# A change to a kernel

A Trainium2 kernel in raw Bass. Each change is traced through the code before it is run; then its result is given, and at the end why.

## The inputs

From the reference program:

~~~python
D_MODEL = 1024
BATCH = 1
SEQ = 256
DEPTH = 1
DEC_BATCH = 8
DEC_SEQ = 1
PAST_LEN = 2048
PAGE_SIZE = 128
HG_HEADS = 8
HG_KEY = 128
HG_VAL = D_MODEL // HG_HEADS
HG_KW = HG_HEADS * HG_KEY
HG_VW = HG_HEADS * HG_VAL
HG_CHUNK = 32
POOL_WINDOWS = (2, 4, 8, 16)
POOL_GROUPS = 4
POOL_W = D_MODEL
POOL_GW = POOL_W // POOL_GROUPS
POOL_BUF = 15
N_EXPERTS = 32
TOP_K = 4
D_FF = D_MODEL
SWIGLU_LIMIT = 7.0
SWIGLU_ALPHA = 1.702
MOE_BLOCK = 128
PLE_DIM = 256
EPS = 1e-6
IN_COLS = 2 * HG_KW + 2 * HG_VW + POOL_W + 2 * D_MODEL
kernel_name = "hgrn2_pool_gated_moe_ple_step"
_drawn_inputs = setup_inputs
def setup_inputs(seed: int = 0) -> dict:
    key = jax.random.key(seed)
    ks = iter(jax.random.split(key, 32))
    def nrm(shape, scale):
        return scale * jax.random.normal(next(ks), shape, jnp.float32)
    def gain(shape):
        return 1.0 + nrm(shape, 0.05)
    return {
        "x_prompt": nrm((BATCH, SEQ, D_MODEL), 1.0),
        "x_sample": nrm((DEC_BATCH, DEC_SEQ, D_MODEL), 1.0),
        "p_prompt": nrm((DEPTH, BATCH, SEQ, PLE_DIM), 1.0),
        "p_sample": nrm((DEPTH, DEC_BATCH, DEC_SEQ, PLE_DIM), 1.0),
        "state_hgrn": nrm((DEPTH, DEC_BATCH, HG_HEADS, HG_KEY, HG_VAL), 0.5),
        "state_pool": nrm((DEPTH, DEC_BATCH, POOL_BUF, POOL_W), 1.0),
        "g_mix": gain((DEPTH, D_MODEL)),
        "w_in": nrm((DEPTH, D_MODEL, IN_COLS), D_MODEL ** -0.5),
        "hg_lb_logits": nrm((DEPTH + 1, HG_KW), 0.1),
        "hg_norm": gain((DEPTH, HG_VAL)),
        "w_pool": nrm((DEPTH, POOL_GROUPS, POOL_GW, POOL_GW), POOL_GW ** -0.5),
        "pool_scale": gain((DEPTH, POOL_W)),
        "w_out": nrm((DEPTH, D_MODEL, D_MODEL), D_MODEL ** -0.5),
        "g_ffn": gain((DEPTH, D_MODEL)),
        "w_router": nrm((DEPTH, D_MODEL, N_EXPERTS), D_MODEL ** -0.5),
        "b_router": nrm((DEPTH, N_EXPERTS), 0.01),
        "w_gate": nrm((DEPTH, N_EXPERTS, D_MODEL, D_FF), D_MODEL ** -0.5),
        "b_gate": nrm((DEPTH, N_EXPERTS, D_FF), 0.01),
        "w_up": nrm((DEPTH, N_EXPERTS, D_MODEL, D_FF), D_MODEL ** -0.5),
        "b_up": nrm((DEPTH, N_EXPERTS, D_FF), 0.01),
        "w_down": nrm((DEPTH, N_EXPERTS, D_FF, D_MODEL), D_FF ** -0.5),
        "b_down": nrm((DEPTH, N_EXPERTS, D_MODEL), 0.01),
        "g_ple": gain((DEPTH, D_MODEL)),
        "w_ple_gate": nrm((DEPTH, D_MODEL, D_MODEL), D_MODEL ** -0.5),
        "w_ple_proj": nrm((DEPTH, PLE_DIM, D_MODEL), PLE_DIM ** -0.5),
        "g_final": gain((D_MODEL,)),
    }
def setup_inputs(seed=0):
    import zlib
    import numpy as np
    out = dict(_drawn_inputs(seed))
    spreads = {}
    factors = {'b_gate': 8.0, 'b_up': 8.0, 'b_down': 8.0, 'g_ple': 7.31}
    for name, (base, spread) in spreads.items():
        noise = np.random.default_rng([zlib.crc32(name.encode()), seed]).standard_normal(out[name].shape)
        drawn = base * np.exp(spread * noise) if base else spread * noise
        out[name] = __import__('jax').numpy.asarray(drawn.astype(out[name].dtype))
    for name, factor in factors.items():
        out[name] = (out[name] * factor).astype(out[name].dtype)
    return out
~~~

## The kernel

This version passes the check below. Parts that the changes do not touch are left out, as marked.

~~~python
from contextlib import ExitStack
import numpy as np
import concourse.bass as bass
from concourse import mybir
F32 = mybir.dt.float32
I32 = mybir.dt.int32
U32 = mybir.dt.uint32
ALU = mybir.AluOpType
ACT = mybir.ActivationFunctionType
AX_X = mybir.AxisListType.X
P = 128
D = 1024
SEQ = 256
NS = 8
T = SEQ + NS
TS = (P, P, NS)
NT = len(TS)
ORD = (2, 0, 1)
KD = D // P
H = 8
CH = 32
# ... lines 22 to 24 left out
NE = 32
TOPK = 4
CAP = 64
NBLK = -(-T // CAP)
# ... lines 29 to 33 left out
HALF = 512
PLE = 256
GRAN = 2048
NGRAN = 3 * D * D // (P * GRAN)
RING = 16
PAIRS = NE // 2
# ... lines 40 to 45 left out
def bank_jobs():
    jobs = []
# ... lines 48 to 78 left out
    jobs += [(("x1", 0, 0), 7, "v"), (("x1", 0, 1), 0, "v")]
    jobs += [(("xq", 2, 0), 1, "v"), (("xq", 0, 0), 2, "v"), (("xq", 0, 1), 5, "v")]
# ... lines 81 to 97 stand in the diff
          w_up, b_up, w_down, b_down, g_ple, w_ple_gate, w_ple_proj, g_final,
          y_prompt, y_sample, new_hgrn_prompt, new_pool_prompt, new_hgrn_sample, new_pool_sample):
    jobs = bank_jobs()
    order = {name: n for n, (name, _, _) in enumerate(jobs)}
    drainer = {name: e for name, _, e in jobs}
    drain_count, before = {}, {}
    seen, last = {"a": 0, "v": 0}, {}
    for name, bank, e in jobs:
        seen[e] += 1
        drain_count[name] = seen[e]
        before[name] = last.get(bank)
        last[bank] = name
    with ExitStack() as ctx:
        def sem(name):
            return ctx.enter_context(nc.semaphore(name))
        arena = ctx.enter_context(nc.sbuf_tensor("arena", [P, 53208], F32))
        bank = [ctx.enter_context(nc.psum_tensor(f"bank{n}", [P, HALF], F32)) for n in range(8)]
        at = [0]
        def take(floats):
            at[0] += floats
            assert at[0] <= 53208, at[0]
            return at[0] - floats
        def view(start, floats, rows=P):
            return arena[0:rows, start:start + floats]
        R = take(NGRAN * GRAN)
        X = take(3 * D)
        HT = take(KD * T)
        HG = take(5 * KD * T)
        V = take(3 * D)
# ... lines 127 to 130 left out
        ident = view(take(P), P)
# ... lines 132 to 135 left out
        BAND = take(4 * (144 + P))
# ... lines 137 to 149 left out
        br_b = view(take(NE), NE)
        gple = view(take(KD), KD)
        gmix = view(take(KD), KD)
        gffn = view(take(KD), KD)
        power = view(take(1), 1)
# ... lines 155 to 161 stand in the diff
        qk = view(take(8), 8, NS)
        def rows3(start):
            return view(start, 3 * D).rearrange("p (t d) -> p t d", t=3)
        def heads(start):
            return view(start, KD * T).rearrange("p (k t) -> p k t", k=KD)
# ... lines 167 to 201 left out
        wproj = view(V + D, 2048).rearrange("p (k n) -> p k n", k=2)
        bias_gu = view(V, HALF)
        bias_dd = view(V + HALF, HALF)
        xT_e = view(G12, D)
        y_sb = sig_sb = view(G12 + D, D)
        g_sb = actT = view(TMP, D)
        u_sb = act_sb = view(G0, D)
        comb = view(BAND, T)
# ... lines 210 to 221 left out
        lg, msk, wdn = (small(NE) for _ in range(3))
        hit = small(TOPK * NE).rearrange("p t (k e) -> p t k e", k=TOPK)
# ... lines 224 to 237 stand in the diff
        filled = sem("bank_filled")
# ... lines 239 to 243 left out
        s_x = [sem(f"x_tile{t}_loaded") for t in range(NT)]
        s_w = [sem(f"w_in_slot{n}_loaded") for n in range(NSLOT)]
        names = ("gmix pscale gffnr lbin hgn br wr wpool s0 wout bufrows bias bdown wproj gple gfin ptok").split()
        ld = {n: sem(f"{n}_loaded") for n in names}
# ... lines 248 to 275 left out
        s_half = [sem(f"first_half_of_last_piece{n}_loaded") for n in range(2)]
# ... lines 277 to 285 stand in the diff
        s_up = sem("up_sums_ready")
# ... lines 287 to 291 left out
        s_xe = sem("expert_input_ready")
        s_cT = sem("combine_matrix_in_psum")
        s_c = sem("combine_matrix_ready")
        s_aT = sem("activation_transposed")
# ... lines 296 to 303 stand in the diff
        s_h2l = sem("normalised_rows_of_last_tile_ready")
        s_early = {n: sem(f"early_piece{n}_loaded") for n in early}
# ... lines 306 to 312 stand in the diff
        s_sqf = sem("final_squares_summed")
# ... lines 314 to 320 left out
        def fill_done(ins, name):
            ins.then_inc(filled, 1)
        def wait_filled(eng, name):
            eng.wait_ge(filled, order[name] + 1)
        def wait_drained(eng, name):
            eng.wait_ge(drained[drainer[name]], drain_count[name])
        def drain_done(ins, name):
            ins.then_inc(drained[drainer[name]], 1)
        def job_bank(name):
            return bank[jobs[order[name]][1]]
        def lanes(t):
            return slice(0, TS[t])
        def toks(t):
            return slice(t * P, t * P + TS[t])
        def halves(h):
            return slice(h * HALF, (h + 1) * HALF)
        def pieces(t):
            return range(2 if t < 2 else 4)
        def cols(t, n):
            return halves(n) if t < 2 else slice(n * 256, (n + 1) * 256)
        def piece(name):
            _, t, n = name
            return job_bank(name)[:, :] if t < 2 else job_bank(name)[32 * n:32 * n + NS, 0:256]
# ... lines 344 to 351 left out
        def turned_bank(name, dst, copy):
# ... lines 353 to 355 left out
            src = job_bank(name)[:, 0:(ks_.stop - ks_.start) * n].rearrange("p (k t) -> p k t", t=n)
# ... lines 357 to 361 left out
        def _(sp):
# ... lines 363 to 427 left out
            for j in range(2):
                for one in range(2):
                    at_ = 2 * NGRAN * PER - 2 + one
                    sp.wait_ge(s_used, 2 * NGRAN * (PAIRS - PER) + at_ + 3)
                    done = s_gr[at_ % RING] if j else s_half[one]
# ... lines 433 to 443 left out
        def _(pool):
# ... lines 445 to 501 left out
            pool.dma_start(bufrows[0:NS * BUF], rows_of).then_inc(ld["bufrows"], 16)
# ... lines 503 to 507 left out
            pool.dma_start(ptok[:, 0:2, :], p_prompt[0, 0].rearrange("(t p) d -> p t d", p=P)).then_inc(ld["ptok"], 16)
            pool.dma_start(ptok[0:NS, 2, :], p_sample[0, :, 0, :]).then_inc(ld["ptok"], 16)
            wait_filled(pool, ("ypT", KD - 1))
            for r in range(4):
                rows = slice(r * NE, (r + 1) * NE)
                pool.dma_start(bias_gu[rows], (b_gate, b_up)[r // 2][0][:, halves(r % 2)]).then_inc(ld["bias"], 16)
                pool.dma_start(bias_dd[rows], b_down[0][:, halves(r % 2)]).then_inc(ld["bdown"], 16)
# ... lines 515 to 517 left out
            for r in range(4):
                rows = slice(r * NE, (r + 1) * NE)
                step(pool.tensor_copy(esel[rows].rearrange("p (e c) -> p e c", e=2),
                                      ident[rows, r * NE:r * NE + 2].unsqueeze(2).to_broadcast([NE, 2, CAP])))
            for r in range(4):
                rows = slice(r * NE, (r + 1) * NE)
                step(pool.tensor_copy(eis[rows, 0:NBLK * NE].rearrange("p (b e) -> p b e", e=NE),
# ... lines 525 to 532 stand in the diff
                for t, first, n, parts_ in ((0, 12, 1, 2), (2, 14, 3, 1), (1, 16, 4, 3)):
                    s = stat[lanes(t), first:first + 1]
                    pool.wait_ge(s_sqf, 6 * r1 + n)
                    step(pool.tensor_scalar(s, s, EPS, None, ALU.add))
                    for c in range(1, parts_):
                        more_ = stat[lanes(t), first + c:first + c + 1]
                        pool.wait_ge(s_sqf, 6 * r1 + n + c)
                        step(pool.tensor_tensor(more_, more_, s, ALU.add))
                        s = more_
                    pool.tensor_tensor(s, s, power[lanes(t)], ALU.pow).then_inc(s_fin, 1)
# ... lines 543 to 547 left out
        def _(pe):
            def begin(name):
                if before[name]:
                    wait_drained(pe, before[name])
# ... lines 552 to 799 left out
            def every_other(k):
                first = 2 * P * (k // 2) + k % 2
# ... lines 802 to 845 left out
            def rank(t, lhs, rows, s, start, stop):
                return pe.matmul(bank[4][rows, t * NE:(t + 1) * NE], lhs, msk[lanes(s), s, :], start=start, stop=stop,
                                 skip_group_check=True)
# ... lines 849 to 864 left out
            def turn_weights():
                pe.wait_ge(s_rt, 4)
                begin(("wT",))
                for t in range(NT):
                    for r in range(4):
# ... lines 870 to 890 stand in the diff
                    begin(("pT", k))
                    for t in range(NT):
                        ins = pe.transpose(job_bank(("pT", k))[:, toks(t)], ptok[lanes(t), t, k * P:(k + 1) * P],
                                           ident[lanes(t), lanes(t)])
                    fill_done(ins, ("pT", k))
            GATE, UP, AT, XG, Y, CT = bank[0:2], bank[2:4], bank[4:6], bank[6:8], bank[0:2], bank[7]
# ... lines 897 to 905 left out
            def gather_samples(halves_=range(2)):
                for k in range(4):
                    for c in halves_:
                        rows = slice(32 * c, 32 * c + NS)
# ... lines 910 to 913 left out
            def turn_half(out, src, c, signal=None):
                for j in range(4):
                    k = 4 * c + j
                    ins = pe.transpose(out[c][:, j * P:(j + 1) * P], src[:, every_other(k)], ident)
# ... lines 918 to 932 stand in the diff
                    for one in range(2):
# ... lines 934 to 944 left out
                def products(m, out, src, first, steps=range(4)):
                    for g in steps:
# ... lines 947 to 952 left out
                        if m == 0 and g == 2:
# ... lines 954 to 972 stand in the diff
                            for one in range(2):
# ... lines 974 to 993 left out
                def biases(rs, n_esel):
                    pe.wait_ge(s_esel, n_esel)
                    for r in rs:
                        rows = slice(r * NE, (r + 1) * NE)
                        pe.matmul((GATE + UP)[r][:, :], esel[rows], bias_gu[rows], start=True, stop=False,
                                  tile_position=(r * NE, 0))
                def next_gate_steps():
                    biases(range(2), i + 2)
                    for g in range(3):
                        if g != 1:
                            pe.wait_ge(s_xe, 2 * i + 3 + g // 2)
# ... lines 1005 to 1014 left out
                if opening:
                    for name in (("lg", 0), ("lg", 1), ("xq", 0, 0), ("x1", 1, 0)):
                        wait_drained(pe, name)
                    pe.wait_ge(ld["bias"], 64)
                    biases(range(4), i + 1)
# ... lines 1020 to 1047 stand in the diff
                for t in range(NT):
                    ins = pe.transpose(CT[:, toks(t)], ohw[lanes(t), t, :], ident[lanes(t), lanes(t)])
                ins.then_inc(s_cT, 1)
                products(2, Y, actT, True).then_inc(s_y, 1)
                pe.wait_ge(s_c, i + 1)
# ... lines 1053 to 1107 stand in the diff
                            if k == KD - 1:
                                fill_done(ins, ("pg" + r, t, n))
                def first_gate(ks):
# ... lines 1111 to 1120 stand in the diff
                                begin(name)
                            ins = pe.matmul(gate_piece(r, 0, half), xT[:, k, toks(0)],
                                            gran[k // 2][:, k % 2, gate_cols(0, half)],
# ... lines 1124 to 1141 stand in the diff
                gate(1, 1)
                gate(1, 2)
# ... lines 1144 to 1158 left out
            with pe.If(more > 0):
                pe.wait_ge(s_out, 64)
                pe.wait_ge(s_oh, PAIRS + 1)
                gather(range(KD))
                gather_samples()
                with pe.Fori(1, NBLK) as b:
                    with pe.Fori(0, PAIRS // PER) as q:
# ... lines 1166 to 1176 stand in the diff
            def copy_out(name, dst, src):
                wait_filled(act, name)
                drain_done(act.activation(dst, src, ACT.Copy), name)
            def turned(tag, dst, tiles=range(NT)):
# ... lines 1181 to 1186 left out
            def rms(s, n, done, lane=0):
                act.wait_ge(s_act, chain[0])
                act.activation(s, s, ACT.Sqrt, bias=eps[lane:lane + s.shape[0]], scale=1.0 / n).then_inc(done, 1)
            def sum_squares(src, dst, s):
                chain[0] += 1
                act.activation(dst, src, ACT.Square, accum_out=s).then_inc(s_act, 1)
            def squares(scratch, count, tiles=range(NT)):
                for t in tiles:
                    if count == 0:
                        act.wait_ge(s_x[t], 16)
                    else:
                        wait_drained(act, ("x1", t, pieces(t)[-1]))
# ... lines 1199 to 1218 left out
            for t in range(2):
                name = ("hT", t, 0)
                wait_filled(act, name)
                for k in range(4):
                    ins = act.activation(hT[:, k, toks(t)], job_bank(name)[:, k * P:(k + 1) * P], ACT.Copy,
                                         scale=gmix[:, k:k + 1])
# ... lines 1225 to 1308 left out
            def pool_gate(blocks):
                for c in blocks:
                    name = ("gbT", c)
                    wait_filled(act, name)
                    drain_done(act.activation(gbT[:, c, :], job_bank(name)[:, 0:T], ACT.Sigmoid), name)
# ... lines 1314 to 1320 left out
            act.activation(h2[32:32 + NS, 2, :], h2[0:NS, 2, :], ACT.Copy).then_inc(s_h2s, 1)
            squares(lambda t: h2[:, t, :], 1, (1,))
            act.wait_ge(s_rinv, 1)
            act.activation(h2[:, 1, :], x[:, 1, :], ACT.Copy, scale=stat[:, 5:6]).then_inc(s_h2l, 1)
# ... lines 1325 to 1327 left out
            def rows_in(i, c):
                act.wait_ge(s_xg, 2 * i + c + 1)
                for k in range(4 * c, 4 * c + 4):
# ... lines 1331 to 1339 stand in the diff
                act.wait_ge(s_gclip, i + 1)
                act.activation(sig_sb, g_sb, ACT.Sigmoid, scale=ALPHA).then_inc(s_gsig, 1)
                if second:
# ... lines 1343 to 1354 stand in the diff
                act.activation(comb, bank[7][:, 0:T], ACT.Copy).then_inc(s_c, 1)
                if last:
                    act.wait_ge(s_yh, 1)
                    act.activation(y_sb[:, halves(0)], bank[0][:, :], ACT.Copy).then_inc(s_yhs, 1)
                else:
                    act.wait_ge(s_y, i + 1)
                    act.activation(y_sb[:, halves(0)], bank[0][:, :], ACT.Copy).then_inc(s_ys, 1)
# ... lines 1362 to 1386 stand in the diff
                    w = gate_cols(t, n) if t < 2 else slice(0, D)
                    nth = 6 * (1 if r else 0) + (0, 3, 2)[t] + n
                    act.wait_ge(s_xfin, nth + 1)
                    if (t, n) == (0, 0):
                        act.wait_ge(s_sq3, first + 3)
                    else:
# ... lines 1393 to 1402 stand in the diff
                    gated(2, n)
# ... lines 1404 to 1414 left out
                act.activation(yout[:, 1, halves(0)], pgs[:, 1, halves(0)], ACT.Copy,
                               scale=stat[:, 18:19]).then_inc(s_yout_a, 1)
# ... lines 1417 to 1424 left out
            with act.If(more > 0):
                act.wait_ge(s_out, 64)
                rows_in(PAIRS, 0)
                rows_in(PAIRS, 1)
# ... lines 1429 to 1437 stand in the diff
            chain = [0]
# ... lines 1439 to 1442 left out
            def copy_out(name, dst, src):
                wait_filled(dve, name)
                drain_done(dve.tensor_copy(dst, src), name)
# ... lines 1446 to 1454 left out
            dve.tensor_reduce(stat[0:NS, 2:3], htok[0:NS, 2, :], AX_X, ALU.add).then_inc(s_sqs, 1)
            for t in range(NT):
# ... lines 1457 to 1459 left out
                dve.tensor_scalar(htok[lanes(t), t, :], x[lanes(t), t, :], s, None, ALU.mult).then_inc(s_rows, 1)
# ... lines 1461 to 1639 left out
            def add_to_x(tag, t, parts_=None):
                for n in parts_ or pieces(t):
                    name = (tag, t, n)
                    wait_filled(dve, name)
                    xs = x[lanes(t), t, cols(t, n)]
                    drain_done(dve.tensor_tensor(xs, piece(name), xs, ALU.add), name)
# ... lines 1646 to 1693 left out
            def logits(c, t):
                rows = slice(c, c + TS[t])
# ... lines 1696 to 1736 left out
            def first_rows_in(c):
                dve.wait_ge(s_xg, c + 1)
                dve.tensor_tensor(xT_e[:, halves(c)].rearrange("p (k c) -> p k c", k=4),
                                  bank[6 + c][:, :].rearrange("p (k c) -> p k c", k=4),
                                  gffn[:, 4 * c:4 * c + 4].unsqueeze(2).to_broadcast([P, 4, P]), ALU.mult).then_inc(s_xe, 1)
# ... lines 1742 to 1745 left out
            drain_done(dve.tensor_scalar(flag, stat[0:1, 16:17], CAP + 0.5, None, ALU.is_gt), ("rank",))
# ... lines 1747 to 1750 left out
            def pair(i, first=False, second=False, last=False):
# ... lines 1752 to 1759 left out
                for c in range(2):
                    ins = dve.tensor_scalar(g_sb[:, halves(c)], bank[c][:, :], LIMIT, None, ALU.min)
                ins.then_inc(s_gclip, 1)
                dve.wait_ge(s_gsig, i + 1)
# ... lines 1764 to 1781 stand in the diff
                ins.then_inc(s_uclip, 1)
                if not last:
# ... lines 1784 to 1786 left out
                dve.scalar_tensor_tensor(act_sb, u_sb, 1.0, g_sb, ALU.add, ALU.mult).then_inc(s_actr, 1)
                for c in range(2):
                    dve.wait_ge(s_aT, 2 * i + c + 1)
# ... lines 1790 to 1855 stand in the diff
                ins.then_inc(s_r3, 1)
                dve.wait_ge(ld["gfin"], 32 if r else 16)
                final(0, halves(0), 0)
                final(0, halves(1), 1)
# ... lines 1860 to 1863 left out
                dve.wait_ge(s_xfin, 6 * r1 + 4)
# ... lines 1865 to 1901 left out
~~~

## The check

Each version is built for the chip and then run in the instruction-level simulator with its race detector on. The run must end, and the outputs must be finite and agree with the reference within bounds. A version can fail by a data race, a semaphore race, a deadlock, NaN or inf, wrong values, a read of memory that it has not written, or a refusal by the build. The simulator fills memory that was never written with NaN and refuses most reads of bytes that still belong to an earlier tile. The race detector takes semaphore waits and drains, with what follows from them, as order. Queue order serves between TensorE's matmuls and transposes, except in the row-tile case below; on another engine it does not order a compute instruction's write after an earlier compute instruction's read, whatever the distance. It also counts as data races, when nothing orders them, two engines on one PSUM bank and 32-partition quadrant, reads included; two matmuls from different row tiles of one tiling mode into one bank and quadrant; and two Pool instructions in which different Q7 cores both read or both write the same 16 partitions, the cores being counted from each operand's start partition. A wait on an engine's compute instruction covers its earlier compute instructions. Most reads of SBUF or PSUM bytes last written under another tensor's name are refused, padding included.

## Change 1, to the kernel above

~~~diff
--- before.py
+++ after.py
@@ -81,17 +81,14 @@
     jobs += [(("x1", 1, 0), 3, "v"), (("lg", 0), 0, "v"), (("x1", 1, 1), 4, "v")]
     jobs += [(("xq", 1, 0), 6, "v"), (("xq", 1, 1), 7, "v"), (("lg", 1), 1, "v")]
     jobs += [(("rank",), 4, "v"), (("wT",), 5, "a")]
-    jobs += [(("bd", t, half), 4 + 2 * t + half, "v") for t in range(2) for half in range(2)]
-    jobs += [(("bd2", half), 4 + half, "v") for half in range(2)]
     jobs += [(("pT", k), 6 + k, "a") for k in range(2)]
+    jobs += [(("pp", 2, j), 6, "a") for j in range(4)]
+    jobs += [(("pp", t, half), 4 + half, "a") for t in range(2) for half in range(2)]
     for r in ("", "2"):
-        jobs += [(("pp" + r, t, half), 4 + half, "a") for t in range(2) for half in range(2)]
-        jobs += [(("pp" + r, 2, j), 6, "a") for j in range(4)]
-        jobs += [(("xT" + r, 0, 0), 7, "a"), (("xT" + r, 0, 1), 0, "v")]
-        jobs += [(("xT" + r, 2, 0), 1, "v"), (("xT" + r, 1, 0), 5, "a"), (("xT" + r, 1, 1), 6, "v")]
+        jobs += [(("xr" + r, t, half), (4, 0, 6)[t] + half, "v") for t in ORD[1:2] + ORD[0:1] + ORD[2:3] for half in range(2)]
         jobs += [(("pg" + r, 0, half), 2 + half, "a") for half in range(2)]
         jobs += [(("pg" + r, 2, j), 4, "a") for j in range(4)]
-        jobs += [(("pg" + r, 1, 0), 7, "a"), (("pg" + r, 1, 1), 0, "a"), (("pg" + r, 1, 2), 1, "a")]
+        jobs += [(("pg" + r, 1, n), 5 + n, "a") for n in range(3)]
     return jobs
 def build(nc, x_prompt, x_sample, p_prompt, p_sample, state_hgrn, state_pool, g_mix, w_in,
           hg_lb_logits, hg_norm, w_pool, pool_scale, w_out, g_ffn, w_router, b_router, w_gate, b_gate,
@@ -155,7 +152,8 @@
         stat = view(take(32), 32)
         eps = view(take(1), 1)
         flag = view(take(1), 1, 1).bitcast(I32)
-        fs = view(take(64), 64).rearrange("p (h b) -> p h b", h=H)
+        FS = take(64)
+        fs = view(FS, 64).rearrange("p (h b) -> p h b", h=H)
         ks = view(take(64), 64).rearrange("p (h b) -> p h b", h=H)
         ebl = view(take(64), 64).rearrange("p (h n) -> p h n", h=H)
         qk_s = view(take(64), 64).rearrange("p (h b) -> p h b", h=H)
@@ -224,14 +222,15 @@
         top, topf, exw = small(8), small(8), small(4)
         topi = small(8).bitcast(U32)
         ssum, rsum = small(1), small(1)
-        wT = view(HG + 10240, T)
+        wT = view(FS, T)
         assert small.at <= D
         ptok = view(BAND + T, 3 * PLE).rearrange("p (t d) -> p t d", t=3)
         pT = [view(MASKS, T), view(DM, T)]
-        pps = [view(HG + 8192, D), view(HG + 9216, D), view(R + 14336, D)]
+        pps = [view(X + t * D, D) for t in range(NT)]
+        xt = heads(HG + 8192)
         gfin_b = view(R + 10240, D)
         xo = rows3(R + 16384)
-        xT = heads(R + 19456)
+        xT = heads(V + HALF)
         pgs = rows3(HG)
         yout = rows3(HG + 3072)
         sq = view(TMP, D)
@@ -277,9 +276,8 @@
         s_ple = [sem(f"embedding_gate_weights{g}_loaded") for g in range(4)]
         s_yh = sem("first_half_of_last_output_in_psum")
         s_yhs = sem("first_half_of_last_output_in_sbuf")
-        s_mixh = sem("combined_half_rows_in_psum")
-        s_xh = sem("first_half_of_x_tile_has_all_experts")
-        s_xTk = sem("turned_slice_of_first_tile_ready")
+        s_xTk = sem("turned_slice_times_gain_ready")
+        s_xTg = sem("turned_x_without_last_pair_times_gain")
         s_ust = sem("pooling_rows_stored")
         s_pooled = sem("pooled_rows_ready")
         s_gate = sem("gate_sums_ready")
@@ -296,8 +294,8 @@
         s_aTs = sem("activation_transposed_in_sbuf")
         s_y = sem("expert_output_in_psum")
         s_ys = sem("expert_output_in_sbuf")
-        s_mix = sem("combined_rows_in_psum")
-        s_free23, s_free45, s_free6 = (sem(f"banks_{n}_added_to_x") for n in ("23", "45", "6"))
+        s_mix = sem("combined_slice_in_psum")
+        s_mixed = sem("combined_slice_added_to_turned_x")
         s_esel = sem("expert_selector_ready")
         s_h2s = sem("sample_rows_in_second_row_group")
         s_rinv = sem("rms_of_last_tile_ready")
@@ -306,7 +304,6 @@
         s_end = sem("experts_done")
         s_stst = sem("prompt_state_stored")
         s_dloop = sem("vector_step_in_expert")
-        s_x3 = sem("x_of_tile_has_all_experts")
         s_sq3 = sem("squares_before_gate_summed")
         s_r3 = sem("rms_before_gate_ready")
         s_xfin = sem("x_final")
@@ -525,8 +522,8 @@
                                       ident[rows, rows].unsqueeze(1).to_broadcast([NE, NBLK, NE])))
             pool.memset(eis[:, NBLK * NE:NTAB], 0.0).then_inc(s_esel, 1)
             def finish(r1):
-                for t in range(NT):
-                    pool.wait_ge(s_sq3, 3 * r1 + t + 1)
+                for n, t in enumerate((0, 2, 1)):
+                    pool.wait_ge(s_sq3, 3 * r1 + n + 1)
                     s = stat[lanes(t), 8 + t:9 + t]
                     step(pool.tensor_scalar(s, s, EPS, None, ALU.add))
                     pool.tensor_tensor(s, s, power[lanes(t)], ALU.pow).then_inc(s_r3, 1)
@@ -870,21 +867,14 @@
                         ins = pe.matmul(bank[5][r * NE:(r + 1) * NE, toks(t)], wdn[lanes(t), t, :],
                                         ident[lanes(t), lanes(t)], start=True, stop=True, tile_position=(0, r * NE))
                 fill_done(ins, ("wT",))
-            def down_biases():
-                pe.wait_ge(ld["bdown"], 64)
-                wait_drained(pe, ("wT",))
-                for t in range(2):
-                    for half in range(2):
-                        name, rows = ("bd", t, half), slice((2 * t + half) * NE, (2 * t + half + 1) * NE)
-                        begin(name)
-                        fill_done(pe.matmul(job_bank(name)[:, :], wT[rows, toks(t)], bias_dd[rows, :], start=True,
-                                            stop=True, tile_position=(rows.start, 0)), name)
-            def sample_down_biases():
-                for half in range(2):
-                    name, rows = ("bd2", half), slice(half * NE, (half + 1) * NE)
-                    begin(name)
-                    fill_done(pe.matmul(job_bank(name)[0:NS, :], wT[rows, toks(2)], bias_dd[rows, :], start=True,
-                                        stop=True, tile_position=(rows.start, 0)), name)
+            def down_bias(k):
+                rows = slice(k // 4 * NE, (k // 4 + 1) * NE)
+                pe.matmul(bank[2 + k % 4][:, 0:T], bias_dd[rows, (k % 4) * P:(k % 4 + 1) * P], wT[rows, :], start=True,
+                          stop=False, skip_group_check=True, tile_position=(rows.start, 0))
+            def turn_x1(k):
+                for t in range(NT):
+                    pe.matmul(bank[2 + k % 4][:, toks(t)], x[lanes(t), t, k * P:(k + 1) * P], ident[lanes(t), lanes(t)],
+                              start=(t == 0), stop=False, skip_group_check=True)
             def turn_embeddings():
                 pe.wait_ge(ld["ptok"], 32)
                 for k in range(2):
@@ -918,15 +908,15 @@
                     if signal and k == 0:
                         ins.then_inc(signal, 1)
                 return ins
-            def project(r, t, n):
-                name = ("pp" + r, t, n)
+            def project(t, n):
+                name = ("pp", t, n)
                 begin(name)
                 for k in range(2):
                     for j in ((n,) if t < 2 else range(4)):
-                        ins = pe.matmul(piece(("pp" + r, t, j)), pT[k][:, toks(t)], wproj[:, k, cols(t, j)],
+                        ins = pe.matmul(piece(("pp", t, j)), pT[k][:, toks(t)], wproj[:, k, cols(t, j)],
                                         start=(k == 0), stop=(k == 1))
                         if k == 1:
-                            fill_done(ins, ("pp" + r, t, j))
+                            fill_done(ins, ("pp", t, j))
             def pair(i0, n, opening=False, second=False, last=False, project_tiles=False, alone=False):
                 i = i0 + n
                 def granules(m, g, n=n):
@@ -954,19 +944,15 @@
                             pe.wait_ge(s_xe, 2 * i + 2)
                         if opening and m == 1 and g == 0:
                             turn_weights()
-                        if second and m == 1 and g == 0:
-                            pe.wait_ge(s_free45, i + 1)
-                            pe.wait_ge(s_free6, i + 1)
-                            down_biases()
-                        if second and m == 1 and g == 2:
-                            sample_down_biases()
                         if second and m == 1 and g == 3:
                             turn_embeddings()
                         if project_tiles and m == 1 and g == 0:
                             pe.wait_ge(ld["wproj"], 16)
-                            pe.wait_ge(s_free45, i + 1)
+                            pe.wait_ge(s_mixed, 8 * (i + 1))
+                            project(2, 0)
                         if project_tiles and m == 1:
-                            project("", g // 2, g % 2)
+                            for half in ((), (0,), (1, 2), (3,))[g]:
+                                project(half // 2, half % 2)
                         halved = last and (m, g) == (2, 3)
                         if halved:
                             w = [gran[(2 * NGRAN * PER - 2 + one) % RING] for one in range(2)]
@@ -1020,28 +1006,25 @@
                     pe.wait_ge(s_xe, 1)
                 elif alone:
                     pe.wait_ge(s_xe, 2 * i + 1)
-                    pe.wait_ge(s_free23, i + 1)
+                    pe.wait_ge(s_mixed, 8 * (i + 1))
                     biases(range(4), i + 1)
                 products(0, GATE, xT_e, False, range(0 if opening or alone else 3, 4)).then_inc(s_gate, 1)
                 if not (opening or alone):
-                    pe.wait_ge(s_free23, i + 1)
+                    pe.wait_ge(s_mixed, 8 * (i + 1))
                     biases(range(2, 4), i + 1)
                 products(1, UP, xT_e, False).then_inc(s_up, 1)
-                pe.wait_ge(s_free6, i + 1)
-                if last:
-                    project("", 2, 0)
-                else:
+                if project_tiles:
+                    wait_drained(pe, ("pp", 2, 3))
+                if not last:
                     if second:
                         wait_drained(pe, ("pT", 1))
                     pe.wait_ge(s_oh, i + 2)
                     gather(range(4), s_used)
                     gather_samples((0,))
                 pe.wait_ge(s_actr, i + 1)
-                pe.wait_ge(s_free45, i + 1)
+                pe.wait_ge(s_mixed, 8 * (i + 1))
                 if project_tiles:
                     wait_drained(pe, ("pp", 1, 1))
-                if second:
-                    wait_drained(pe, ("bd2", 1))
                 for c in range(2):
                     turn_half(AT, act_sb, c, s_used if last else None).then_inc(s_aT, 1)
                 pe.wait_ge(s_ohw, i + 1)
@@ -1053,55 +1036,48 @@
                 if not last:
                     gather(range(4, KD), s_used)
                     gather_samples((1,))
-                def mix_half(t, c):
-                    out = (UP, AT)[t][c][:, :] if t < 2 else bank[6][32 * c:32 * c + NS, :]
-                    return pe.matmul(out, comb[:, toks(t)], y_sb[:, halves(c)], start=True, stop=True)
-                def mix(t):
-                    for c in range(2):
-                        ins = mix_half(t, c)
-                    ins.then_inc(s_mix, 1)
-                def last_mix(t, c):
-                    ins = mix_half(t, c)
-                    if (t, c) == (2, 1):
-                        ins.then_inc(s_mix, NT)
-                    else:
-                        ins.then_inc(s_mixh, 1)
+                def mix(ks, banks):
+                    for k in ks:
+                        out = bank[banks[k]][:, 0:T]
+                        if opening:
+                            turn_x1(k)
+                        if second:
+                            down_bias(k)
+                        pe.matmul(out, y_sb[:, k * P:(k + 1) * P], comb, start=not (opening or second), stop=True,
+                                  skip_group_check=True).then_inc(s_mix, 1)
                 if last:
-                    wait_drained(pe, ("pp", 2, 3))
                     pe.wait_ge(s_yhs, 1)
-                    last_mix(0, 0)
+                    mix(range(4), (2, 3, 4, 5, 6, 7, 0, 1))
                     pe.wait_ge(s_ys, 2 * i + 2)
-                    last_mix(0, 1)
-                    finish("", last_mix)
+                    mix(range(4, KD), (2, 3, 4, 5, 6, 7, 0, 1))
+                    finish("")
                 else:
                     pe.wait_ge(s_ys, 2 * i + 2)
                     if not alone:
                         next_gate_steps()
-                    mix(0)
-                    mix(1)
-                    pe.wait_ge(s_xe, 2 * i + 3)
-                    mix(2)
-            def finish(r, mix=None):
-                first = 3 if r else 0
-                def turn(t, halves_=None):
-                    n = TS[t]
-                    for half in halves_ or range(2 if t < 2 else 1):
-                        if mix and (t, half) == (0, 0):
-                            pe.wait_ge(s_xh, 1)
-                        else:
-                            pe.wait_ge(s_x3, first + t + 1)
-                        name = ("xT" + r, t, half)
+                    if opening:
+                        for name in (("wT",), ("rank",)):
+                            wait_drained(pe, name)
+                    if second:
+                        pe.wait_ge(ld["bdown"], 64)
+                    mix(range(4), (2, 3, 4, 5))
+                    for k in range(4, KD):
+                        pe.wait_ge(s_mixed, 8 * (i + 1) + k - 3)
+                        mix((k,), (2, 3, 4, 5, 2, 3, 4, 5))
+            def finish(r):
+                blocks = NBLK if r else 1
+                def turn_back(t):
+                    pe.wait_ge(s_mixed, 8 * (blocks * PAIRS + 1))
+                    for half in range(2):
+                        name = ("xr" + r, t, half)
                         begin(name)
-                        for j, k in enumerate(range(4 * half, 4 * half + 4) if t < 2 else range(KD)):
-                            ins = pe.transpose(job_bank(name)[:, j * n:(j + 1) * n], x[0:n, t, k * P:(k + 1) * P],
-                                               ident[0:n, 0:n])
+                        for j in range(4):
+                            ins = pe.transpose(job_bank(name)[lanes(t), j * P:(j + 1) * P], xt[:, 4 * half + j, toks(t)], ident)
                         fill_done(ins, name)
                 def gate(t, half):
                     name = ("pg" + r, t, half)
                     begin(name)
                     for k in range(KD):
-                        if k % 4 == 0 and (t < 2 or k == 0):
-                            wait_drained(pe, ("xT" + r, t, k // 4))
                         for n in ((half,) if t < 2 else range(4)):
                             ins = pe.matmul(gate_piece(r, t, n), xT[:, k, toks(t)], gran[k // 2][:, k % 2, gate_cols(t, n)],
                                             start=(k == 0), stop=(k == KD - 1))
@@ -1111,10 +1087,9 @@
                     for k in ks:
                         if k % 2 == 0:
                             pe.wait_ge(s_ple[k // 2], 32 if r else 16)
-                        if k < 3:
-                            pe.wait_ge(s_xTk, first + k + 1)
-                        elif k < 5:
-                            wait_drained(pe, ("xT" + r, 0, k - 3))
+                        pe.wait_ge(s_xTk, (KD if r else 0) + k + 1)
+                        if k == 0:
+                            pe.wait_ge(s_mixed, 8 * (blocks * PAIRS if r else PAIRS + 1) + 2)
                         for half in range(2):
                             name = ("pg" + r, 0, half)
                             if k == 0:
@@ -1124,18 +1099,11 @@
                                             start=(k == 0), stop=(k == KD - 1))
                             if k == KD - 1:
                                 fill_done(ins, name)
-                turn(0, (0,))
-                if mix:
-                    mix(1, 0)
-                turn(0, (1,))
                 first_gate(range(4))
-                if mix:
-                    mix(1, 1)
-                    mix(2, 0)
-                    mix(2, 1)
+                turn_back(0)
                 first_gate(range(4, 6))
-                turn(2)
-                turn(1)
+                turn_back(2)
+                turn_back(1)
                 first_gate(range(6, KD))
                 gate(2, 0)
                 gate(1, 0)
@@ -1166,11 +1134,6 @@
                         for n in range(PER):
                             pair(b * PAIRS + PER * q, n, alone=True)
                 pe.wait_ge(s_xe, 2 * NBLK * PAIRS + 2)
-                pe.wait_ge(s_x3, 2 * NT)
-                for t in range(2):
-                    for n in range(2):
-                        project("2", t, n)
-                project("2", 2, 0)
                 finish("2")
         @block.scalar
         def _(act):
@@ -1331,9 +1294,13 @@
                     ins = act.activation(xT_e[:, k * P:(k + 1) * P], bank[6 + c][:, (k % 4) * P:(k % 4 + 1) * P], ACT.Copy,
                                          scale=gffn[:, k:k + 1])
                 ins.then_inc(s_xe, 1)
-            def projected(r, t, n):
-                name = ("pp" + r, t, n)
+            def projected(t, n):
+                name = ("pp", t, n)
                 copy_out(name, pps[t][lanes(t), cols(t, n)], piece(name))
+            def times_gain(pairs, done):
+                act.wait_ge(s_mixed, 8 * (pairs + 1))
+                for k in range(KD):
+                    act.activation(xT[:, k, :], xt[:, k, :], ACT.Copy, scale=gple[:, k:k + 1]).then_inc(done, 1)
             def pair(i, first=False, second=False, last=False, project_tiles=False):
                 if first:
                     copy_out(("wT",), wT, bank[5][:, 0:T])
@@ -1343,12 +1310,13 @@
                     for k in range(2):
                         copy_out(("pT", k), pT[k], job_bank(("pT", k))[:, 0:T])
                 if project_tiles:
+                    for n in range(4):
+                        projected(2, n)
                     for t in range(2):
                         for n in range(2):
-                            projected("", t, n)
+                            projected(t, n)
                 if last:
-                    for j in range(4):
-                        projected("", 2, j)
+                    times_gain(PAIRS - 1, s_xTg)
                 if not last:
                     rows_in(i + 1, 0)
                 act.wait_ge(s_cT, i + 1)
@@ -1362,25 +1330,16 @@
                     rows_in(i + 1, 1)
             def finish(r):
                 first = 3 if r else 0
-                def turned_x(t):
-                    name = ("xT" + r, t, 0)
-                    wait_filled(act, name)
-                    for j in range(4):
-                        ins = act.activation(xT[:, j, toks(t)], job_bank(name)[:, j * P:(j + 1) * P], ACT.Copy,
-                                             scale=gple[:, j:j + 1])
-                        if t == 0 and j < 3:
-                            ins.then_inc(s_xTk, 1)
-                    drain_done(ins, name)
                 def sum_x(t):
-                    act.wait_ge(s_x3, first + t + 1)
-                    if t:
-                        act.wait_ge(s_sq3, first + t)
-                    act.activation(sq[lanes(t)], x[lanes(t), t, :], ACT.Square, scale=1.0 / 32,
+                    wait_drained(act, ("xr" + r, t, 1))
+                    if t != ORD[1]:
+                        act.wait_ge(s_sq3, first + (0, 2, 1)[t])
+                    act.activation(sq[lanes(t)], xo[lanes(t), t, :], ACT.Square, scale=1.0 / 32,
                                    accum_out=stat[lanes(t), 8 + t:9 + t]).then_inc(s_sq3, 1)
                 def gated(t, n):
                     name, c = ("pg" + r, t, n), (32 * n if t == 2 else 0)
                     wait_filled(act, name)
-                    act.wait_ge(s_r3, (4 if r else 0) + (1, 2, 4)[t])
+                    act.wait_ge(s_r3, (4 if r else 0) + (1, 3, 4)[t])
                     drain_done(act.activation(pgs[lanes(t), t, gate_cols(t, n)], gate_piece(r, t, n), ACT.Sigmoid,
                                               scale=stat[c:c + TS[t], 8 + t:9 + t]), name)
                 def sum_final(t, n, c):
@@ -1393,10 +1352,10 @@
                         act.wait_ge(s_sqf, nth)
                     act.activation(sq[lanes(t), w], xo[lanes(t), t, w], ACT.Square, scale=1.0 / 32,
                                    accum_out=stat[lanes(t), c:c + 1]).then_inc(s_sqf, 1)
-                turned_x(0)
-                for t in range(NT):
+                if r:
+                    times_gain(NBLK * PAIRS, s_xTk)
+                for t in (0, 2, 1):
                     sum_x(t)
-                turned_x(1)
                 gated(0, 0)
                 gated(0, 1)
                 for n in range(4):
@@ -1429,9 +1388,6 @@
                 with act.Fori(1, NBLK) as b:
                     with act.Fori(0, PAIRS) as e:
                         pair(b * PAIRS + e)
-                for t in range(NT):
-                    for n in pieces(t):
-                        projected("2", t, n)
                 finish("2")
         @block.vector
         def _(dve):
@@ -1764,18 +1720,8 @@
                 dve.tensor_tensor(g_sb, g_sb, sig_sb, ALU.mult).then_inc(s_dloop, 1)
                 if first:
                     wait_drained(dve, ("wT",))
-                    dve.memset(stat[:, 20:21], 0.0).then_inc(s_free23, 1)
-                    dve.memset(stat[:, 21:22], 0.0).then_inc(s_free6, 1)
-                    dve.memset(stat[:, 23:24], 0.0).then_inc(s_free45, 1)
+                    dve.memset(stat[:, 20:21], 0.0).then_inc(s_mixed, 8)
                     dve.wait_ge(s_esel, 1)
-                if second:
-                    for t in range(2):
-                        add_to_x("bd", t)
-                    for half in range(2):
-                        name, xs = ("bd2", half), x[0:NS, 2, halves(half)]
-                        wait_filled(dve, name)
-                        drain_done(dve.tensor_tensor(xs, job_bank(name)[0:NS, :], xs, ALU.add), name)
-                    wait_drained(dve, name)
                 dve.wait_ge(s_up, i + 1)
                 for c in range(2):
                     ins = dve.tensor_scalar(u_sb[:, halves(c)], bank[2 + c][:, :], LIMIT, -LIMIT, ALU.min, ALU.max)
@@ -1790,66 +1736,44 @@
                     dve.tensor_copy(actT[:, halves(c)], bank[4 + c][:, :]).then_inc(s_aTs, 1)
                 dve.wait_ge(s_y, i + 1)
                 dve.tensor_copy(y_sb[:, halves(1)], bank[1][:, :]).then_inc(s_ys, 2 if last else 1)
-                def add_tile(t, done):
-                    dve.wait_ge(s_mix, 3 * i + t + 1)
-                    for c in range(2):
-                        xs = x[lanes(t), t, halves(c)]
-                        src = bank[2 + 2 * t + c][:, :] if t < 2 else bank[6][32 * c:32 * c + NS, :]
-                        ins = dve.tensor_tensor(xs, src, xs, ALU.add)
-                    ins.then_inc(done, 1)
-                def add_half(t, c, done):
-                    dve.wait_ge(s_mixh, 2 * t + c + 1)
-                    xs = x[lanes(t), t, halves(c)]
-                    dve.tensor_tensor(xs, bank[2 + 2 * t + c][:, :], xs, ALU.add).then_inc(done, 1)
-                def add_last(t):
-                    if t == 2:
-                        return add_tile(2, s_free6)
-                    add_half(t, 0, s_xh)
-                    add_half(t, 1, (s_free23, s_free45)[t])
                 if last:
-                    finish("", add_last)
+                    for k in range(KD):
+                        src = bank[(2 + k) % 8][:, 0:T]
+                        dve.wait_ge(s_mix, 8 * i + k + 1)
+                        dve.wait_ge(s_xTg, k + 1)
+                        dve.scalar_tensor_tensor(xT[:, k, :], src, gple[:, k:k + 1], xT[:, k, :], ALU.mult, ALU.add)\
+                           .then_inc(s_xTk, 1)
+                        dve.tensor_tensor(xt[:, k, :], src, xt[:, k, :], ALU.add).then_inc(s_mixed, 1)
+                    finish("")
                 else:
-                    for t, done in ((0, s_free23), (1, s_free45), (2, s_free6)):
-                        add_tile(t, done)
-                    dve.wait_ge(s_free6, i + 2)
-            def finish(r, add_tile=None):
+                    for k in range(KD):
+                        src = bank[2 + k % 4][:, 0:T]
+                        dve.wait_ge(s_mix, 8 * i + k + 1)
+                        if first:
+                            ins = dve.tensor_copy(xt[:, k, :], src)
+                        else:
+                            ins = dve.tensor_tensor(xt[:, k, :], src, xt[:, k, :], ALU.add)
+                        ins.then_inc(s_mixed, 1)
+                    dve.wait_ge(s_mixed, 8 * (i + 2))
+            def finish(r):
                 r1 = 1 if r else 0
-                free = (s_free23, s_free45, s_free6)
-                def all_in(t):
-                    if add_tile:
-                        add_tile(t)
-                        if t < 2:
-                            dve.wait_ge(s_xh, t + 1)
-                        dve.wait_ge(free[t], PAIRS + 1)
-                    dve.memset(stat[:, 21 + t:22 + t], 0.0).then_inc(s_x3, 1)
-                def turned_x(t):
-                    name = ("xT" + r, t, 1 if t < 2 else 0)
-                    wait_filled(dve, name)
-                    for j, k in enumerate(range(4, KD) if t < 2 else range(KD)):
-                        ins = dve.tensor_scalar(xT[:, k, toks(t)], job_bank(name)[:, j * TS[t]:(j + 1) * TS[t]],
-                                                gple[:, k:k + 1], None, ALU.mult)
-                    drain_done(ins, name)
+                def rows_of_x(t):
+                    for half in range(2):
+                        name = ("xr" + r, t, half)
+                        wait_filled(dve, name)
+                        drain_done(dve.tensor_copy(xo[lanes(t), t, halves(half)], job_bank(name)[lanes(t), :]), name)
                 def final(t, w, n):
                     wait_drained(dve, ("pg" + r, t, n))
                     o = pgs[lanes(t), t, w]
                     step(dve.tensor_tensor(o, pps[t][lanes(t), w], o, ALU.mult))
-                    dve.tensor_tensor(xo[lanes(t), t, w], x[lanes(t), t, w], o, ALU.add).then_inc(s_xfin, 1)
+                    dve.tensor_tensor(xo[lanes(t), t, w], xo[lanes(t), t, w], o, ALU.add).then_inc(s_xfin, 1)
                 def scale(t, w, c):
                     dve.wait_ge(s_fin, 3 * r1 + (1, 3, 2)[t])
                     b = stat[lanes(t), c:c + 1]
                     dve.scalar_tensor_tensor(yout[lanes(t), t, w], xo[lanes(t), t, w], b, gfin_b[lanes(t), w],
                                              ALU.mult, ALU.mult).then_inc(s_yout, 1)
-                if add_tile:
-                    all_in(0)
-                    turned_x(0)
-                    all_in(1)
-                    all_in(2)
-                else:
-                    for t in range(NT):
-                        all_in(t)
-                    turned_x(0)
-                turned_x(2)
-                turned_x(1)
+                for t in (0, 2, 1):
+                    rows_of_x(t)
                 dve.wait_ge(s_r3, 4 * r1 + 3)
                 for c in range(1, 4):
                     ins = dve.tensor_copy(stat[32 * c:32 * c + NS, 10:11], stat[0:NS, 10:11])
~~~

### Trace

1. The diff, in order.
- Job table: the `bd`, `bd2` and `xT` jobs go. `pp` (banks 6, 4, 5) is listed once, `xr` is added on banks 4/5, 0/1, 6/7, and `pg` tile 1 moves to banks 5, 6, 7.
- Views: `wT` moves to `FS`, `pps` to `X`, `xt` is new at `HG + 8192`, and `xT` moves to `V + HALF`.
- Semaphores: `s_mixed` and `s_xTg` are new. `s_mixh`, `s_xh`, `s_free*` and `s_x3` go.
- Pool: `finish` takes the tiles in order 0, 2, 1.
- PE: `down_bias`, `turn_x1`, a single `project`, `mix` by slice k, `turn_back`, and new waits in `first_gate`.
- ACT: `times_gain`, `projected`, and `sum_x` over `xo`.
- DVE: `memset ... then_inc(s_mixed, 8)`, an eight-slice add into `xt`, and `rows_of_x`.

2. Does `wT` (264 floats at `FS`) run past its room? From `FS` the takes are 64 + 64 + 64 + 64 for `fs`, `ks`, `ebl`, `qk_s`, then 8 for `qk`: 264 exactly. It fits.

3. Does `xt` fit? KD*T = 8*264 = 2112, so it ends at HG + 10304. HG holds 5*2112 = 10560, and `wT` no longer sits at HG + 10240. It fits. The gran slot addresses are left out.

4. `xT` covers V+512 to V+2624, over `bias_dd` (V+512..1024) and part of `wproj` (V+1024..3072). Can ACT overwrite these while PE reads them? `times_gain(PAIRS - 1, s_xTg)` stands after the `projected` calls in ACT's code, and each of those waits for its fill, so `wproj` has been read by then in whichever pair projects. `bias_dd` is read only in the second pair, which earlier `s_mix` and `s_mixed` counts cover. `bias_gu` ends at V+512 and is untouched. Closed.

5. `pps` lies over `x`. The last printed reads of `x` in the pair code are those of `turn_x1` in the opening pair. ACT writes `pps` after a later PE fill, and the Trainium skill's TensorE page says matmuls complete in program order. `final` now reads `xo`. Closed.

6. Opening mix, k = 0: `turn_x1` puts three matmuls in bank 2, columns 0-127, 128-255 and 256-263, with `start` only on t = 0. The PSUM page says that start clears the whole bank's bits, so the t = 1 and t = 2 columns overwrite. The expert product with `start=False` then adds onto all 264 columns. DVE copies the sum to `xt`, so every `xt` byte is written before it is read. In the second pair, `down_bias(k)` takes block k//4 of `bias_dd`, whose row block r holds half r%2; k = 5 gives block 1, columns 128-255, which is right.

7. Do two row tiles meet in one bank? `biases` writes bank 2 from row 64, and `down_bias(0)` writes it from row 0. Between them stand `s_up`, DVE's clip and the wait `s_actr`. For k = 4, `s_mixed >= 8*(i+1)+1` requires DVE's read of bank 2 for k = 0. Closed.

8. Projection fills: at g = 0 the calls are (2,0) then none, at g = 1 (0,0), at g = 2 (0,1) and (1,0), at g = 3 (1,1). The job order is pp2 j 0-3, then (0,0), (0,1), (1,0), (1,1). ACT drains in the same order. Bank 6 is released by ("pp",2,3) before the next gather. This closes.

9. `s_mixed` counts. PAIRS = 32 // 2 = 16. The memset in the first pair gives 8. Each pair adds one for each of eight slices. Pair 0 ends at 16, pair 7 at 72, pair 14 at 128. PE's wait in pair i is `8*(i+1)`: 8 for pair 0, 64 for pair 7, 128 for pair 15. These are met. ACT's `times_gain(15, ...)` waits for 8*16 = 128, met after pair 14.

10. Last pair, i = 15. PE's mix banks are (2,3,4,5,6,7,0,1) and DVE's source is `bank[(2 + k) % 8]`, so they agree. `s_mix` waits run from 121 to 128. PE reaches 8*16 = 128 increments. DVE waits for `s_xTg >= k+1`, which ACT supplies eight times, then increments `s_xTk` and `s_mixed`. The final values are `s_xTk` = 8 and `s_mixed` = 128 + 8 = 136.

11. What does `finish("")` on PE ask for? `blocks = NBLK if r else 1` gives 1. `turn_back` waits for 8*(1*16+1) = 136, which is met. `first_gate(range(4))` comes before it, and at k = 0 has `pe.wait_ge(s_mixed, 8 * (blocks * PAIRS if r else PAIRS + 1) + 2)`. The conditional lies inside the parentheses. With r = "" it yields PAIRS + 1 = 17, so the wait is 8*17 + 2 = 138, against the 136 available.

12. Can anything else raise `s_mixed` by two? The name is new in this diff, so left-out unchanged lines cannot increment it. The printed increments are the memset, the slice adds of the non-last pairs, and those of the last pair. The only further pairs are in the `If(more > 0)` path, which each engine issues after its first finish. PE stands in the first finish, before its own `If`, and DVE's `rows_of_x(0)` waits for ("xr", 0, 0), which `turn_back(0)` fills only after `first_gate(range(4))`. ACT's `sum_x(0)` waits for the drain of ("xr", 0, 1). Nobody advances.

13. For r = "2" the same expression gives 8*NBLK*16 + 2, below the final 8*(NBLK*16+1). The `s_xTk` wait before it already implies all slices, so that branch is harmless. It does not help the first finish, which always runs.

14. Other fresh accesses in finish: `xr` outputs use `lanes(t)` rows and 512 columns of one bank, and `rows_of_x` copies the same lanes. `final` reads `xo` after the `pg` drain, which follows the rms of `xo`. None fails before PE's wait.

15. Forecast: PE stops at the first embedding-gate matmul, on `s_mixed >= 138` with the count ending at 136. This is certain on every schedule, and no printed race or wrong read comes before it. The run should end in a deadlock.

Verdict before the run: it deadlocks (chance of passing: 3 in 100).

### Result

The version deadlocked.

~~~text
DeadlockException: Deadlock detected!
simulate(): machine quiescent with 23 timeline(s) still parked — deadlock:
  core 0 I-1066: parked on SemWait { wait: SyncWait { sync_type: semaphore, id: 214, ant_name: Some("squares_before_gate_summed"), wait_mode: sem_ge_imm, wait_value: Some(1), wait_reg: None }, receive_overhead_ns: 35 }
  core 0 I-3565: parked on SemWait { wait: SyncWait { sync_type: semaphore, id: 203, ant_name: Some("combined_slice_added_to_turned_x"), wait_mode: sem_ge_imm, wait_value: Some(138), wait_reg: None }, receive_overhead_ns: 12 }
  core 0 I-4707: parked on SemWait { wait: SyncWait { sync_type: semaphore, id: 102, ant_name: Some("bank_drained_by_vector"), wait_mode: sem_ge_imm, wait_value: Some(83), wait_reg: None }, receive_overhead_ns: 8 }
[cut]
~~~

## Trying a fix

Steps 10 to 12 found it: I-3565 is PE's k = 0 wait in `first_gate`, `s_mixed` at least 138 where 136 is the end. Only slices 0 and 1, which free banks 2 and 3, are needed: 8 * 16 + 2 = 130. The printed message is cut.

~~~diff
--- before.py
+++ after.py
@@ -1090,5 +1090,5 @@
                         pe.wait_ge(s_xTk, (KD if r else 0) + k + 1)
                         if k == 0:
-                            pe.wait_ge(s_mixed, 8 * (blocks * PAIRS if r else PAIRS + 1) + 2)
+                            pe.wait_ge(s_mixed, 8 * blocks * PAIRS + 2)
                         for half in range(2):
                             name = ("pg" + r, 0, half)
~~~

DVE reaches 130 after its adds of slices 0 and 1, whose last reads of banks 2 and 3 precede those increments, so PE may write there. For "2" the value is unchanged, and `s_xTk` already implies every slice. The later count of 136 in `turn_back` is reachable. The risk is a fault in the new finish that the deadlock hid, or an overlap of `xt` or `wT` with a left-out view; the printed waits show none. Chance of passing: 82 in 100.

The patched version passed the check.

The run confirms that 130 is reached and that nothing behind it in the always-run finish stops. The patch cures the fault, keeps the wait that protects banks 2 and 3, and gives up no part of the change. The value for "2" stays as it was, and whether the check entered the `more > 0` path is not shown. The patched version was not run on a chip.

## Why change 1 failed

The deciding rule is the code's own count: a wait for at least a value above the sum of all increments that can come before it never ends. The Trainium skill's page on debugging hangs lists unsatisfiable semaphore waits as a cause, so a chip would hang as well (not run).

Before the change, `turn(0, (1,))` stood ahead of `first_gate` and waited for `s_x3`, which DVE raised only after its adds from banks 2 and 3.

The trace in hindsight. Step 11 decided it by giving the conditional its real grouping, and step 12 by showing that nothing else can supply the missing two; both hold. Step 13 holds too: with NBLK = 5 its figure is 642, below the final 648, and `times_gain` waits for 648 before `s_xTk` rises in that branch. Step 3 left the slot addresses open, and step 5 rested on printed reads of `x` only. The patched version carries the same layout and passes, so within the simulator neither led to a failure.

To carry over. When a rewrite introduces a counting semaphore, add up every increment before each wait and expand a conditional expression in the threshold with its real grouping, for each branch; a threshold above the total reachable at that point is a certain hang.
